# A change to a kernel

A Trainium2 kernel in raw Bass. Each change is traced through the code before it is run; then its result is given, and at the end why.

## The inputs

From the reference program:

~~~python
D_MODEL = 1024
BATCH = 1
SEQ = 1024
DEPTH = 2
DEC_BATCH = 1
DEC_SEQ = 64
PAST_LEN = 512
CHUNK = 64
WIDTH_A = 512
WIDTH_B = 512
MIX_WIDTH = WIDTH_A + WIDTH_B
SSM_GROUP_CH = 16
SSM_GROUPS = WIDTH_A // SSM_GROUP_CH
SSM_STATE = 64
POOL_WINDOWS = (2, 4, 8, 16)
POOL_GROUPS = len(POOL_WINDOWS)
POOL_GROUP_CH = WIDTH_B // POOL_GROUPS
POOL_HIST = max(POOL_WINDOWS) - 1
D_FF = 4 * D_MODEL
RMS_EPS = 1e-5
DT_MIN = 1e-3
DT_MAX = 1e-1
kernel_name = "s5_pool_hybrid_stream_step"
_drawn_inputs = setup_inputs
def setup_inputs(seed: int = 0) -> dict:
    key = jax.random.key(seed)
    ks = jax.random.split(key, 24)
    f32 = jnp.float32
    nrm = lambda k, s, sc: jax.random.normal(k, s, f32) * sc
    n_idx = jnp.arange(SSM_STATE, dtype=f32)
    lam_re = -0.5 + 0.01 * jax.random.normal(ks[5], (DEPTH, SSM_GROUPS, SSM_STATE), f32)
    lam_im = math.pi * n_idx[None, None, :] + 0.01 * jax.random.normal(ks[6], (DEPTH, SSM_GROUPS, SSM_STATE), f32)
    log_dt = jax.random.uniform(ks[7], (DEPTH, SSM_GROUPS), f32, math.log(DT_MIN), math.log(DT_MAX))
    return {
        "x_prompt": nrm(ks[0], (BATCH, SEQ, D_MODEL), 1.0),
        "x_sample": nrm(ks[1], (DEC_BATCH, DEC_SEQ, D_MODEL), 1.0),
        "state_ssm_re": nrm(ks[2], (DEPTH, DEC_BATCH, SSM_GROUPS, SSM_STATE), 0.1),
        "state_ssm_im": nrm(ks[3], (DEPTH, DEC_BATCH, SSM_GROUPS, SSM_STATE), 0.1),
        "state_pool": nrm(ks[4], (DEPTH, DEC_BATCH, POOL_HIST, WIDTH_B), 1.0),
        "g_mix": 1.0 + nrm(ks[8], (DEPTH, D_MODEL), 0.02),
        "g_ffn": 1.0 + nrm(ks[9], (DEPTH, D_MODEL), 0.02),
        "w_in": nrm(ks[10], (DEPTH, D_MODEL, MIX_WIDTH), D_MODEL ** -0.5),
        "ssm_lambda_re": lam_re,
        "ssm_lambda_im": lam_im,
        "ssm_log_dt": log_dt,
        "ssm_b_re": nrm(ks[11], (DEPTH, SSM_GROUPS, SSM_STATE, SSM_GROUP_CH), (2 * SSM_GROUP_CH) ** -0.5),
        "ssm_b_im": nrm(ks[12], (DEPTH, SSM_GROUPS, SSM_STATE, SSM_GROUP_CH), (2 * SSM_GROUP_CH) ** -0.5),
        "ssm_c_re": nrm(ks[13], (DEPTH, SSM_GROUPS, SSM_GROUP_CH, SSM_STATE), (2 * SSM_STATE) ** -0.5),
        "ssm_c_im": nrm(ks[14], (DEPTH, SSM_GROUPS, SSM_GROUP_CH, SSM_STATE), (2 * SSM_STATE) ** -0.5),
        "ssm_d": nrm(ks[15], (DEPTH, WIDTH_A), 1.0),
        "w_glu": nrm(ks[16], (DEPTH, WIDTH_A, WIDTH_A), WIDTH_A ** -0.5),
        "w_pool": nrm(ks[17], (DEPTH, POOL_GROUPS, POOL_GROUP_CH, POOL_GROUP_CH), POOL_GROUP_CH ** -0.5),
        "pool_scale": 1.0 + nrm(ks[18], (DEPTH, WIDTH_B), 0.05),
        "w_out": nrm(ks[19], (DEPTH, MIX_WIDTH, D_MODEL), MIX_WIDTH ** -0.5),
        "w_ff1": nrm(ks[20], (DEPTH, D_MODEL, D_FF), D_MODEL ** -0.5),
        "w_ff2": nrm(ks[21], (DEPTH, D_FF, D_MODEL), D_FF ** -0.5),
        "g_final": 1.0 + nrm(ks[22], (D_MODEL,), 0.02),
    }
def setup_inputs(seed=0):
    import zlib
    import numpy as np
    out = dict(_drawn_inputs(seed))
    spreads = {}
    factors = {'ssm_lambda_re': 3.14, 'ssm_c_re': 3.127, 'ssm_c_im': 3.169, 'g_final': 2.815}
    for name, (base, spread) in spreads.items():
        noise = np.random.default_rng([zlib.crc32(name.encode()), seed]).standard_normal(out[name].shape)
        drawn = base * np.exp(spread * noise) if base else spread * noise
        out[name] = __import__('jax').numpy.asarray(drawn.astype(out[name].dtype))
    for name, factor in factors.items():
        out[name] = (out[name] * factor).astype(out[name].dtype)
    return out
~~~

## The kernel

This version passes the check below. Parts that the changes do not touch are left out, as marked.

~~~python
from contextlib import ExitStack
import numpy as np
import concourse.bass as bass
from concourse import mybir
F32 = mybir.dt.float32
F32R = mybir.dt.float32r
ALU = mybir.AluOpType
ACT = mybir.ActivationFunctionType
P = 128
DM = 1024
LAYERS = 2
SEQ, DSEQ = 1024, 64
BLK = 8
JP, JS = SEQ // BLK, DSEQ // BLK
J = JP + JS
JW = J + 1
T = BLK * J
KD = DM // P
KA = 4
DFF = 4 * DM
GROUPS, CH, ST = 32, 16, 64
# ... lines 22 to 25 left out
B_WIN, B_WOB, B_GLU, B_WOA, B_FF = 0, 8, 12, 14, 18
FFC = DFF // P // KD
NB = B_FF
NSRC = B_FF + 2 * KD * FFC
NC = 2 * FFC
HT = T // 4
PT = 2 * HT
OPS = 14 + KD
# ... lines 34 to 40 stand in the diff
T_WIN, T_POOL, T_WOB, T_GLU, T_WOA, T_FF = 0, 8, 12, 20, 24, 32
NT = T_FF
# ... lines 43 to 51 left out
L_FFN, L_NEXT, L_SCALE, NLP = 0, 8, 16, 20
# ... lines 53 to 87 left out
def hybrid_trunk(nc, x_in, w_blocks, w_pool, prep_in, gain0, layer_in, dstate_in,
                 y_out, pool_out, ssm_out):
    x_hist = nc.dram_tensor("x_kept", (KD, P, T), F32, kind="Internal").ap()
# ... lines 91 to 97 left out
    with ExitStack() as ctx:
# ... lines 99 to 103 left out
        def sem(name):
            return ctx.enter_context(nc.semaphore(name))
# ... lines 106 to 116 left out
        H = KD * T
        hhi = at("h_high", H, [P, KD, T], F32R)
# ... lines 119 to 123 left out
        bhi = at("b_high", H, [P, 7, KA, HT], F32R)
        blo = at("b_low", H + 7 * KA * HT, [P, 7, KA, HT], F32R)
        F = H + 14 * KA * HT
        tf = at("t_sums", F, [P, 4, HT])
        u2 = at("u2", F, [P, HT])
        u3 = at("u3", F + HT, [P, HT])
        b1 = at("b1", F + 4 * HT, [P, PT])
        p1 = at("p1", F + 4 * HT, [P, HT])
        s1sum = at("s1", F + 6 * HT, [P, 512])
# ... lines 133 to 195 left out
        last_sq = at("last_squares", E, [P, 2, PT])
        A = R + 6144
        rms = at("rms", A, [P, T])
        late = at("dve_products_late", A, [P, 4, 4 * J])
        tr = at("work_r", A + 1088, [P, T])
        ts = at("work_s", A + 2176, [P, T])
        hr = at("hidden_r", A + 1088, [P, 2, PT])
        hsq = at("hidden_squares", A + 2176, [P, 2, PT])
        S = A + 3264
        ones = at("ones", S, [P, P])
        g0 = at("gain_0", S + 128, [P, KD])
        lp = at("layer_params", S + 136, [P, NLP])
        rmag = at("decay", S + 160, [P, GP])
# ... lines 209 to 215 stand in the diff
        wlo_made = sem("wlo_made")
        tile_done = sem("tile_done")
        tile_free = sem("tile_free")
# ... lines 219 to 224 left out
        sq_made = sem("sq_made")
        first_added = sem("first_added")
        sq_added = sem("sq_added")
        hhi_made = sem("hhi_made")
        h_made = sem("h_made")
        x_kept = sem("x_kept_s")
        rstd = sem("rstd")
        ones_set = sem("ones_set")
        dve = sem("dve_step")
# ... lines 234 to 276 left out
        b1_made = sem("b1_made")
        bhi_made = sem("bhi_made")
# ... lines 279 to 284 stand in the diff
        op_lo = sem("op_lo")
        op_done = sem("op_done")
        p1_kept = sem("p1_kept")
        u2_made = sem("u2_made")
        u3_made = sem("u3_made")
        u4_made = sem("u4_made")
        c11_made = sem("c11_made")
        c12_made = sem("c12_made")
        c21_made = sem("c21_made")
        c22_made = sem("c22_made")
        hr_made = sem("hr_made")
        hsq_made = sem("hsq_made")
        f2_free = sem("f2_free")
# ... lines 298 to 303 left out
        def f32(ap):
            return ap.bitcast(F32)
        def halves(tile, flat, also=()):
            yield (tile[:, 0:2, 0:WIDE], flat[:, 0:2 * WIDE].rearrange("p (c n) -> p c n", c=2),
                   *(a[:, 0:2 * WIDE].rearrange("p (c n) -> p c n", c=2) for a in also))
            yield (tile[:, 2, 0:2 * J], flat[:, 2 * WIDE:T], *(a[:, 2 * WIDE:T] for a in also))
        class Steps:
            def __init__(self, eng, semaphore):
                self.eng, self.sem, self.n = eng, semaphore, 0
            def __call__(self, ins):
                ins.then_inc(self.sem, 1)
                self.n += 1
            def wait(self):
                if self.n:
                    self.eng.wait_ge(self.sem, self.n)
        def operand(l, n):
            if l == LAYERS - 1 and n >= LOPS - 2:
# ... lines 321 to 327 left out
        def ff_landed(l, n):
            return 16 * (n // 4 + 1 + (l * (NB // 2 + FFB // 4) + NB // 2 if n % 4 < 2 else l * FFB // 4))
        def operand_source(n):
            i = n % OPS
            if i >= 14:
# ... lines 333 to 347 stand in the diff
        KERNELS = {9: 0, 11: 1, 12: 2, 14: 3}
        block = ctx.enter_context(nc.Block())
        @block.sync
        def _(sp):
            def fetch(b):
                l, n = divmod(b, NB)
                if b > 1:
                    sp.wait_ge(wlo_made, b - 1)
                if l and n < 2:
                    sp.wait_ge(op_lo, LOPS - 6 + 2 * n)
# ... lines 358 to 360 left out
            def fetch_ff(l, n):
# ... lines 362 to 370 left out
                first = l * NSRC + B_FF + 16 * (cc // 2)
# ... lines 372 to 404 left out
            for l in range(LAYERS):
                LB, LT = l * NB, l * NT
# ... lines 407 to 444 left out
        def _(pe):
# ... lines 446 to 498 left out
            def drives(l, q):
# ... lines 500 to 504 left out
                for g in range(4):
# ... lines 506 to 508 left out
                    for ri in range(2):
                        for gl in range(2):
                            mm = pe.matmul(out[ST * gl:ST * gl + ST, ri * J:(ri + 1) * J],
# ... lines 512 to 520 left out
            for l in range(LAYERS):
                LB, LT = l * NB, l * NT
                def first_tiles():
# ... lines 524 to 526 left out
                    for k in range(KD):
# ... lines 528 to 531 left out
                        mm = products(0, 0, k, k, hhi, hlo, k == 0, k == KD - 1)
                        if k == KD - 1:
                            mm.then_inc(tile_done, 1)
# ... lines 535 to 537 left out
                        if k:
                            products(1, 1, k - 1, k - 1, hhi, hlo, k == 1, False)
                    products(1, 1, KD - 1, KD - 1, hhi, hlo, False, True).then_inc(tile_done, 1)
                if l == 0:
                    first_tiles()
                for t in range(0 if l else 2, KD):
# ... lines 544 to 550 stand in the diff
                        if t == 1 and k == 1:
                            sum_part(2 * l, 0)
# ... lines 553 to 555 left out
                    product(t % 2, t % 2, 0, KD, hhi, hlo, ready)
# ... lines 557 to 566 left out
                for i in range(KA):
# ... lines 568 to 570 left out
                    for c, (a, b) in enumerate(CHUNKS):
                        out = ps[i % 2][:, c, 0:(b - a) * J].rearrange("p (t j) -> p t j", j=J)
                        pe.matmul(out[:, :, 0:JP], wp[:, k, :], ub[:, k, a:b, 2:2 + JP], start=True, stop=True)
                        mm = pe.matmul(out[:, :, JP:J], wp[:, k, :], ub[:, k, a:b, JP + 4:J + 4],
# ... lines 575 to 584 left out
                def carry(q):
# ... lines 586 to 592 left out
                    for u in range(4 * q, 4 * q + 4, 2):
# ... lines 594 to 599 left out
                        for i in range(2):
                            for ri in range(2):
                                for gl in range(2):
                                    rows = slice(ST * gl, ST * gl + ST)
                                    mm = pe.matmul(sm[gl][:, i * J:(i + 1) * J], cy[rows, u + i, ri, :],
# ... lines 605 to 633 left out
                for n in range(2):
                    tile_at(LT + T_GLU + n)
# ... lines 636 to 644 left out
                for n in range(KD):
                    half_tile(B_WOA, T_WOA, n, yah, yal, None if n else lambda k: pe.wait_ge(ya_made, l * KA + k + 1))
                pe.wait_ge(carry_free, l * GP + GP)
                L = l * LOPS
# ... lines 649 to 671 stand in the diff
                    wh, wl = operand(l, OPS * p + 14 + t)
# ... lines 673 to 679 stand in the diff
                    return mm
                for p in range(2 * NC):
# ... lines 682 to 693 left out
                    hid = KA * (2 * NC * l + p)
# ... lines 695 to 703 stand in the diff
                    pe.wait_ge(hid_made, hid + 3)
# ... lines 705 to 707 left out
                    for t in range(2):
# ... lines 709 to 715 stand in the diff
                        if l == 0 and t == 6 and p in KERNELS:
                            kernels(1, KERNELS[p])
            def last_products(i, ks):
                _, m, cols, out = last_tile(i)
                wh, wl = operand(1, LOPS - KD + m)
                for k in ks:
                    for n, (wt, xt) in enumerate(((wh, ghi), (wh, glo), (wl, ghi))):
                        mm = pe.matmul(out, wt[:, k * P:(k + 1) * P], xt[:, k, cols.start - PT:cols.stop - PT],
                                       start=(k == HID_ORDER[0] and n == 0), stop=(k == HID_ORDER[-1] and n == 2))
                return mm
            u = 4 * NC * LAYERS - 2
            hid = KA * (2 * NC * LAYERS - 1)
            pe.wait_ge(u4_made, u + 2)
            pe.wait_ge(c22_made, u + 2)
            pe.wait_ge(c21_made, u + 2)
            pe.wait_ge(c12_made, u + 1)
# ... lines 732 to 741 left out
            for i in range(4, 2 * KD):
                if i == 5:
                    pe.wait_ge(c12_made, u + 2)
                if i >= 6:
                    pe.wait_ge(last_free, i - 5)
                if i < KD:
                    pe.wait_ge(op_lo, LAYERS * LOPS - KD + i + 1)
# ... lines 749 to 753 left out
        def _(act):
            act.sem_inc(small_free, 2)
            def split_hi(b):
                act.wait_ge(raw_landed[b % 2], 16 * (b // NB * (NB // 2 + FFB // 4) + b % NB // 2 + 1))
                act.activation(w_parts(b)[0], raw[:, b % 2, :], ACT.Copy).then_inc(whi_made, 1)
            def ahead(b, last_tile):
                if b < LAYERS * NB:
# ... lines 761 to 774 stand in the diff
                    n = SM["sum", phase, c]
                    act.wait_ge(small_done, n + 1)
                    act.activation(rms[:, a * J:b * J], sm[n % 2][:, 0:(b - a) * J], ACT.Sqrt,
                                   scale=1.0 / DM, bias=eps_col[:, :]).then_inc(small_free, 1)
            def turns(l, q):
# ... lines 780 to 787 left out
                for ri in range(2):
                    n = SM["turn", l, q, ri]
                    act.wait_ge(small_done, n + 1)
                    act.activation(d.bt[:, :, ri, :], sm[n % 2][:, :].rearrange("p (g n) -> p g n", n=P),
                                   ACT.Copy).then_inc(small_free, 1)
# ... lines 793 to 858 left out
            for l in range(LAYERS):
                LB, LT = l * NB, l * NT
# ... lines 861 to 945 left out
                for m in range(KA):
                    act.wait_ge(tile_done, LT + T_GLU + m + 1)
                    for pt_, out in halves(ps[m % 2], (tr, ts)[m % 2][:, :]):
                        ins = act.activation(out, pt_, ACT.Sigmoid)
                    ins.then_inc(sig_made, 1)
                    if m % 2:
                        ahead(LB + B_GLU + m // 2 + 2, LT + T_GLU + m)
                    act.wait_ge(tile_free, LT + T_GLU + m + 1 + 2)
                    act.activation(yah[:, m, :], ya[:, m, :], ACT.Copy).then_inc(yah_made, 1)
                L = l * LOPS
                FT = 2 * NC * KD * l
                def high(n):
                    p, i = divmod(n, OPS)
                    if l == LAYERS - 1 and n >= LOPS - 2:
                        act.wait_ge(op_done, L + LOPS - KD)
                    elif n >= RING:
                        act.wait_ge(op_done, L + n - RING + 1)
                    else:
                        act.wait_ge(tile_done, LT + T_FF - (2 if n < 2 else 0))
                    if i < 14:
                        j, k = divmod(i, 7)
                        u = 2 * (2 * NC * l + p) + j
                        if k in (0, 3, 5):
# ... lines 969 to 995 stand in the diff
                    act.wait_ge(hr_made, n + 1)
                    if n > 1:
                        act.wait_ge(hid_made, n - 1)
# ... lines 999 to 1015 stand in the diff
                    high(n)
                for p in range(2 * NC):
# ... lines 1018 to 1028 stand in the diff
                                hidden_squares(u - 1, 1)
                                hidden_squares(u - 1, 0)
                        late_unit = p == 0 and j == 0
# ... lines 1032 to 1037 stand in the diff
                        if late_unit:
                            roots(2 * l + 1, (0, 1))
# ... lines 1040 to 1042 left out
                    if l and p == 2 * NC - 1:
                        high(LOPS - 2)
                        high(LOPS - 1)
                        break
                    if p == 0:
                        roots(2 * l + 1, (2,))
# ... lines 1049 to 1055 stand in the diff
                        if l == 0:
                            if p == ANGLES and t == 0:
# ... lines 1058 to 1060 left out
                            if p in DRIVES and t == 3:
                                turns(1, DRIVES[p])
# ... lines 1063 to 1073 stand in the diff
                            if t > 2:
                                act.wait_ge(sq_added, 21 + t - 2)
                            act.activation(last_sq[:, t % 2, :] if t else rms[:, 0:PT], x[:, t, 0:PT],
                                           ACT.Square).then_inc(sq_made, 1)
            for i in range(2 * KD):
                c, m, cols, _ = last_tile(i)
                act.wait_ge(last_free, i + 1)
                if m > 2:
                    act.wait_ge(sq_added, 28 + 7 * c + m - 2)
                act.activation(((tr, ts)[m % 2] if m else rms)[:, cols], x[:, m, cols], ACT.Square).then_inc(sq_made, 1)
# ... lines 1084 to 1091 left out
        def _(v):
# ... lines 1093 to 1104 left out
            def low_h(m, n, gain):
                v.wait_ge(hhi_made, n + 1)
                v.scalar_tensor_tensor(hlo[:, m, :], x[:, m, :], gain[:, m:m + 1], f32(hhi[:, m, :]),
                                       ALU.mult, ALU.subtract).then_inc(h_made, 1)
# ... lines 1109 to 1376 left out
            for l in range(LAYERS):
                LB, LT = l * NB, l * NT
                def win_a(t):
# ... lines 1380 to 1382 left out
                    for pt_, out, r in halves(ps[t % 2], (tr, ts)[t % 2][:, :], (rms[:, :],)):
                        ins = v.tensor_tensor(out, pt_, r, ALU.mult)
# ... lines 1385 to 1391 left out
                def win_b(t):
# ... lines 1393 to 1401 left out
                    for ch, (a, b) in (((0, 2), (0, 6)), ((2, 3), (6, 8))):
                        nt = (b - a) // (ch[1] - ch[0])
                        src = ps[t % 2][:, ch[0]:ch[1], 0:nt * J].rearrange("p c (t j) -> p c t j", j=J)
                        r = rms[:, a * J:b * J].rearrange("p (c t j) -> p c t j", t=nt, j=J)
                        dst = ub[:, k, a:b, :].rearrange("p (c t) j -> p c t j", t=nt)
                        for f, g in ((slice(0, JP), slice(2, JP + 2)), (slice(JP, J), slice(JP + 4, J + 4))):
                            ins = v.tensor_tensor(dst[:, :, :, g], src[:, :, :, f], r[:, :, :, f], ALU.mult)
                    ins.then_inc(tile_free, 1)
                    v.wait_ge(tile_free, LT + t + 1 + 2)
                    for n, e in ((0, JP), (1, J + 2)):
                        ins = v.tensor_copy(hist[:, k, :, n, :], ub[:, k, :, e:e + 2])
                    ins.then_inc(hist_made, 1)
                    if l:
                        split_lo(LB + t + 2)
                def y_b(i):
                    k = KA - 1 - i
                    v.wait_ge(ybh_made, l * KA + i + 1)
                    for pt_, out, hi in halves(ps[i % 2], ybl[:, k, :], (f32(ybh[:, k, :]),)):
# ... lines 1420 to 1429 stand in the diff
                    add_to_x(LT + T_WOB + m, m)
                    if m % 2 and m < 7:
# ... lines 1432 to 1540 left out
                L = l * LOPS
                def ff_weights(n):
# ... lines 1543 to 1545 left out
                    wa, wb = ff_raw(2 * (j % 2)), ff_raw(2 * (j % 2) + 1)
                    a11, a12, a21, a22 = wa[:, 0:512], wa[:, 512:1024], wb[:, 0:512], wb[:, 512:1024]
                    if i < 14 and k == 0:
                        for b in (8 * p + 2 * j, 8 * p + 2 * j + 1):
                            v.wait_ge(raw_landed[b % 4], ff_landed(l, b))
                        if u:
                            v.wait_ge(op_lo, L + n + 1 - (3 if j else 11 if n else 4))
                        v.tensor_tensor(s1sum[:, :], a21, a22, ALU.add).then_inc(s_made, 1)
                        v.wait_ge(s_made, 4 * u + 1)
                        v.tensor_tensor(a21, a11, a21, ALU.subtract).then_inc(s_made, 1)
                    v.wait_ge(op_hi, L + n + 1)
                    hi, lo = operand(l, n)
                    v.tensor_tensor(lo, operand_source(n), f32(hi), ALU.subtract).then_inc(op_lo, 1)
                    if i < 14 and k == 0:
                        v.wait_ge(s_made, 4 * u + 2)
                        v.wait_ge(op_lo, L + n + 1)
                        v.tensor_tensor(a11, s1sum[:, :], a11, ALU.subtract).then_inc(s_made, 1)
                    if i < 14 and k == 3:
                        v.wait_ge(s_made, 4 * u + 3)
# ... lines 1565 to 1579 stand in the diff
                    step.wait()
# ... lines 1581 to 1588 stand in the diff
                    v.tensor_tensor(blo[:, 3:7, k, :], tf[:, :, :], f32(bhi[:, 3:7, k, :]),
                                    ALU.subtract).then_inc(bt_made, 1)
                def product_done(p, j, i):
                    v.wait_ge(op_done, L + OPS * p + 7 * j + i + 1)
                def hr_free(u, i):
                    if u:
# ... lines 1595 to 1635 stand in the diff
                    if i:
                        v.wait_ge(c22_made, u + 1)
                        v.wait_ge(c21_made, u + 1)
                    else:
                        v.wait_ge(c11_made, u + 1)
                        v.wait_ge(c12_made, u + 1)
                    v.scalar_tensor_tensor(hr[:, i, :], hr[:, i, :], 0.0, rms[:, a:a + PT],
                                           ALU.max, ALU.mult).then_inc(hr_made, 1)
                def hidden_low(p, j, i):
# ... lines 1645 to 1647 left out
                    v.tensor_tensor(glo[:, m, :], hsq[:, i, :], f32(ghi[:, m, :]), ALU.subtract).then_inc(hid_made, 1)
                def more(p, i):
# ... lines 1650 to 1673 stand in the diff
                        sum_u4(0, 0)
                        more(0, 4)
                        c21(0, 0)
                        more(0, 5)
                        c12(0, 0)
# ... lines 1679 to 1690 stand in the diff
                        units = ()
                    else:
                        units = (0,)
# ... lines 1694 to 1701 stand in the diff
                        more(p, 7 * j + 3)
                        c22(p, j)
                        sum_u4(p, j)
                        more(p, 7 * j + 4)
# ... lines 1706 to 1709 left out
                        if j == 0:
                            more(p, 5)
                        hidden_low(p, j, 1)
                        if j == 0:
                            more(p, 6)
                        hidden_low(p, j, 0)
                    more(p, 12)
                    more(p, 13)
                    if l and p == 2 * NC - 1:
                        ff_weights(LOPS - 2)
                        ff_weights(LOPS - 1)
                        break
                    for t in range(KD):
                        if p == NC - 1 and t % 2 == 0:
# ... lines 1724 to 1730 stand in the diff
                        if l == 0:
# ... lines 1732 to 1740 left out
                                carry_weights(1, KERNELS[p])
# ... lines 1742 to 1748 stand in the diff
                            last_inverse(0, 2)
                        elif p == NC + 3:
                            outputs(0, PT, t, t + 1)
            for i in range(2 * KD):
                c, m, cols, out = last_tile(i)
                v.wait_ge(last_done, i + 1)
                v.tensor_tensor(x[:, m, cols], out, x[:, m, cols], ALU.add).then_inc(last_free, 1)
                if c and m == 3:
                    last_inverse(2, 3)
                if c and m > 3:
                    outputs(2 * HT, 3 * HT, 2 * (m - 4), 2 * (m - 3))
            last_inverse(3, 4)
            outputs(3 * HT, 4 * HT, 0, KD)
        @block.gpsimd
        def _(pool):
            def add_squares(phase):
                for m in range(1, KD):
                    pool.wait_ge(sq_made, 8 * phase + m + 1)
# ... lines 1767 to 1881 left out
        for wt, k0, n in ((w_out, KA, KD), (w_glu, 0, KA), (w_out, 0, KD)):
# ... lines 1883 to 1934 left out
~~~

## The check

Each version is built for the chip and then run in the instruction-level simulator with its race detector on. The run must end, and the outputs must be finite and agree with the reference within bounds. A version can fail by a data race, a semaphore race, a deadlock, NaN or inf, wrong values, a read of memory that it has not written, or a refusal by the build. The simulator fills memory that was never written with NaN and refuses most reads of bytes that still belong to an earlier tile.

## Change 1, to the kernel above

~~~diff
--- before.py
+++ after.py
@@ -34,7 +34,7 @@
 LOPS = 2 * NC * OPS
 RING = 6
 FFB = 2 * NC * 8
-UNIT = ((0, 0), (4, 2), (5, 1), (1, 0), (3, 2), (6, 1), (2, 0))
+UNIT = ((0, 0), (5, 1), (4, 2), (1, 0), (3, 2), (6, 1), (2, 0))
 WOA_ORDER = (0, 1, 4, 5, 2, 3, 6, 7)
 WOA_READY = {2: 0, 3: 1, 6: 2, 7: 3}
 HID_ORDER = (2, 0, 3, 1)
@@ -209,7 +209,8 @@
         eps_col = at("epsilon", S + 176, [P, 1])
         dd = at("d_and_init", S + 184, [P, ND])
         prep_of = [Prep(l) for l in range(LAYERS)]
-        ps = [ctx.enter_context(nc.psum_tensor(f"tile{i}", [P, 3, 512], F32)) for i in range(2)]
+        tiles = ctx.enter_context(nc.psum_tensor("tile", [P, 6, 512], F32))
+        ps = [tiles[:, 3 * i:3 * i + 3, :] for i in range(2)]
         sm = [ctx.enter_context(nc.psum_tensor(f"small{i}", [P, 512], F32)) for i in range(2)]
         raw_landed = [sem(f"raw_landed{i}") for i in range(4)]
         whi_made = sem("whi_made")
@@ -279,6 +280,9 @@
         thi_made = sem("thi_made")
         t_made = sem("t_made")
         bx_made = sem("bx_made")
+        b11hi_made = sem("b11hi_made")
+        b11_made = sem("b11_made")
+        woa_first = sem("woa_first")
         bt_made = sem("bt_made")
         s_made = sem("s_made")
         op_hi = sem("op_hi")
@@ -333,15 +337,17 @@
                 return ff_raw((i - 14) // 2)[:, 512 * (i % 2):512 * (i % 2) + 512]
             j, k = divmod(i, 7)
             wa, wb = ff_raw(2 * j), ff_raw(2 * j + 1)
-            return (wa[:, 0:512], wa[:, 0:512], wb[:, 0:512], wa[:, 512:1024], s1sum[:, :], wb[:, 512:1024],
+            return (wa[:, 0:512], wb[:, 0:512], wa[:, 0:512], wa[:, 512:1024], s1sum[:, :], wb[:, 512:1024],
                     wa[:, 512:1024])[k]
+        def bank(j, c):
+            return tiles[:, 5 * j + (1 - 2 * j) * c, 0:HT]
         def frames(p):
             return slice(p // NC * PT, p // NC * PT + PT)
         def w_parts(b):
             return whi[:, b % 2, :], wlo[:, b % 2, :]
         def last_tile(i):
             c, m = divmod(i, KD)
-            return c, m, slice(PT + c * HT, PT + c * HT + HT), ps[i % 6 // 3][:, (i + 1) % 3, 0:HT]
+            return c, m, slice(PT + c * HT, PT + c * HT + HT), tiles[:, i % 6, 0:HT]
         ANGLES, DISCRETISED = 1, 2
         ROTATIONS = {3: 0, 4: 1, 5: 2, 6: 3}
         DRIVES = {8: 0, 10: 1, 12: 2, 13: 3}
@@ -544,7 +550,7 @@
                     tile_at(LT + t)
                     block_at(LB + t)
                     if l and t < 2:
-                        pe.wait_ge(f2_free, 2 * NC * KD - 1 + t)
+                        pe.wait_ge(f2_free, 2 * NC * KD)
                     def ready(k):
                         if t == 0:
                             pe.wait_ge(h_made, l * 8 + k + 1)
@@ -649,23 +655,25 @@
                 def unit(p, j):
                     u = 2 * (2 * NC * l + p) + j
                     n0 = OPS * p + 7 * j
-                    for i, (o, bank) in enumerate(UNIT):
+                    for i, (o, c) in enumerate(UNIT):
                         wh, wl = operand(l, n0 + i)
                         pe.wait_ge(op_lo, L + n0 + i + 1)
                         if i == 0:
                             if p == 0:
                                 pe.wait_ge(tile_free, LT + T_FF - 1 + j + 2)
+                            else:
+                                pe.wait_ge(f2_free, KD * (2 * NC * l + p) - 1)
                             if u > 1:
                                 pe.wait_ge(c12_made, u - 1)
-                        if i == 1 and p:
-                            pe.wait_ge(f2_free, KD * (2 * NC * l + p) - 1 + j)
+                        if i == 2 and p:
+                            pe.wait_ge(f2_free, KD * (2 * NC * l + p))
                         if i > 2:
                             pe.wait_ge((p1_kept, u2_made, u3_made, c11_made)[i - 3], u + 1)
                         for k in range(KA):
                             if p % NC == 0 and j == 0 and i < 2:
-                                pe.wait_ge((bx_made, bt_made)[i], KA * (2 * l + p // NC) + k + 1)
+                                pe.wait_ge((b11_made, bt_made)[i], KA * (2 * l + p // NC) + k + 1)
                             for a, (wt, xt) in enumerate(((wh, bhi), (wh, blo), (wl, bhi))):
-                                mm = pe.matmul(ps[j][:, bank, 0:HT], wt[:, k * P:(k + 1) * P], xt[:, o, k, :],
+                                mm = pe.matmul(bank(j, c), wt[:, k * P:(k + 1) * P], xt[:, o, k, :],
                                                start=(k == 0 and a == 0), stop=(k == KA - 1 and a == 2))
                         mm.then_inc(op_done, 1)
                 def ff2(p, t, ks):
@@ -673,7 +681,7 @@
                     for k in ks:
                         for a, (wt, xt) in enumerate(((wh, ghi), (wh, glo), (wl, ghi))):
                             for h in range(2):
-                                mm = pe.matmul(ps[t % 2][:, 1 + h, 0:HT], wt[:, k * P:(k + 1) * P],
+                                mm = pe.matmul(tiles[:, 2 * (t % 3) + h, 0:HT], wt[:, k * P:(k + 1) * P],
                                                xt[:, k, h * HT:h * HT + HT],
                                                start=(k == HID_ORDER[0] and a == 0),
                                                stop=(k == HID_ORDER[-1] and a == 2))
@@ -695,9 +703,11 @@
                     u = 2 * (2 * NC * l + p)
                     for t in range(2):
                         pe.wait_ge(op_lo, L + OPS * p + 14 + t + 1)
-                        pe.wait_ge(u4_made, u + t + 1)
-                        pe.wait_ge(c22_made, u + t + 1)
-                        pe.wait_ge(c21_made, u + t + 1)
+                        if t == 0:
+                            pe.wait_ge(c12_made, u + 1)
+                        else:
+                            pe.wait_ge(c22_made, u + 2)
+                            pe.wait_ge(u4_made, u + 2)
                         if t == 0:
                             pe.wait_ge(hid_made, hid + 2)
                         ff2(p, t, HID_ORDER[0:2])
@@ -709,7 +719,10 @@
                         ff2(p, t, HID_ORDER[3:4]).then_inc(op_done, 1)
                     for t in range(2, KD):
                         pe.wait_ge(op_lo, L + OPS * p + 14 + t + 1)
-                        pe.wait_ge(f2_free, KD * (2 * NC * l + p) + t - 1)
+                        if t == 2:
+                            pe.wait_ge(c12_made, u + 2)
+                        else:
+                            pe.wait_ge(f2_free, KD * (2 * NC * l + p) + t - 2)
                         ff2(p, t, HID_ORDER).then_inc(op_done, 1)
                         if l == 0 and t == 3 and p in DRIVES:
                             turns(1, DRIVES[p])
@@ -761,14 +774,12 @@
                     act.wait_ge(tile_done, last_tile + 1)
                     split_hi(b)
             def finish(m, phase, gain, keep):
+                act.activation(hhi[:, m, :], x[:, m, :], ACT.Copy, scale=gain[:, m:m + 1]).then_inc(hhi_made, 1)
                 if m > 2:
                     act.wait_ge(sq_added, 7 * (phase - 1) + m - 2)
                 dst = (tr, ts)[m % 2] if m else rms
                 act.activation(dst[:, :], x[:, m, :], ACT.Square).then_inc(sq_made, 1)
-                if gain is not None:
-                    act.activation(hhi[:, m, :], x[:, m, :], ACT.Copy, scale=gain[:, m:m + 1]).then_inc(hhi_made, 1)
-                if keep is not None:
-                    act.dma_start(keep, x[:, m, :]).then_inc(x_kept, 16)
+                act.dma_start(keep, x[:, m, :]).then_inc(x_kept, 16)
             def roots(phase, parts=range(3)):
                 for c in parts:
                     a, b = CHUNKS[c]
@@ -969,27 +980,36 @@
                             b = 8 * p + 2 * j + k // 5
                             act.wait_ge(raw_landed[b % 4], ff_landed(l, b))
                         else:
-                            act.wait_ge(s_made, 4 * u + {1: 3, 2: 2, 4: 1, 6: 4}[k])
+                            act.wait_ge(s_made, 4 * u + {1: 2, 2: 3, 4: 1, 6: 4}[k])
                     else:
                         b = 8 * p + 4 + (i - 14) // 2
                         act.wait_ge(raw_landed[b % 4], ff_landed(l, b))
                     act.activation(operand(l, n)[0], operand_source(n), ACT.Copy).then_inc(op_hi, 1)
-                def b_high(s, k):
+                def b_high_1(s, k):
                     c = 2 * l + s
                     if s:
                         act.wait_ge(op_done, L + OPS * NC - KD)
                         act.wait_ge(c11_made, 2 * (2 * NC * l + NC))
                     if c or k:
                         act.wait_ge(t_made, KA * c + k)
-                    f = slice(PT * s, PT * s + PT)
-                    g1, g2 = (lp[:, L_FFN + i:L_FFN + i + 1] for i in (k, KA + k))
-                    act.activation(b1[:, :], x[:, k, f], ACT.Copy, scale=g1).then_inc(b1_made, 1)
-                    act.activation(bhi[:, 0, k, :], x[:, k, PT * s:PT * s + HT], ACT.Copy, scale=g1)
-                    act.activation(bhi[:, 1:3, k, :], x[:, KA + k, f].rearrange("p (h n) -> p h n", h=2),
-                                   ACT.Copy, scale=g2).then_inc(bhi_made, 1)
+                    act.activation(b1[:, :], x[:, k, PT * s:PT * s + PT], ACT.Copy,
+                                   scale=lp[:, L_FFN + k:L_FFN + k + 1]).then_inc(b1_made, 1)
+                    act.activation(bhi[:, 0, k, :], x[:, k, PT * s:PT * s + HT], ACT.Copy,
+                                   scale=lp[:, L_FFN + k:L_FFN + k + 1]).then_inc(b11hi_made, 1)
+                def b_high_2(s, k):
+                    act.activation(bhi[:, 1:3, k, :],
+                                   x[:, KA + k, PT * s:PT * s + PT].rearrange("p (h n) -> p h n", h=2),
+                                   ACT.Copy, scale=lp[:, L_FFN + KA + k:L_FFN + KA + k + 1]).then_inc(bhi_made, 1)
                 def t_high(s, k):
                     act.wait_ge(t_made, KA * (2 * l + s) + k + 1)
                     act.activation(bhi[:, 3:7, k, :], tf[:, :, :], ACT.Copy).then_inc(thi_made, 1)
+                def keep_p1(p, j):
+                    u = 2 * (2 * NC * l + p) + j
+                    act.wait_ge(op_done, L + OPS * p + 7 * j + 1)
+                    if u:
+                        act.wait_ge(u2_made, u)
+                        act.wait_ge(c11_made, u)
+                    act.activation(p1[:, :], bank(j, 0), ACT.Copy).then_inc(p1_kept, 1)
                 def hidden_squares(u, i):
                     n = 2 * u + (1 - i)
                     m = u % 2 + 2 * i
@@ -999,17 +1019,22 @@
                     act.activation(hsq[:, i, :], hr[:, i, :], ACT.Square).then_inc(hsq_made, 1)
                     act.activation(ghi[:, m, :], hr[:, i, :], ACT.Square).then_inc(hsq_made, 1)
                 for i, m in enumerate(WOA_ORDER):
-                    act.wait_ge(tile_free, LT + T_WOA + i + 1 + 2)
+                    act.wait_ge(woa_first, KD * l + i + 1)
                     if i in WOA_READY:
-                        b_high(0, WOA_READY[i])
-                    if i > 2:
-                        act.wait_ge(sq_added, 7 * 2 * l + i - 2)
-                    act.activation(((tr, ts)[i % 2] if i else rms)[:, :], x[:, m, :], ACT.Square).then_inc(sq_made, 1)
+                        if i < 7:
+                            b_high_1(0, WOA_READY[i])
+                        b_high_2(0, WOA_READY[i])
                     if i in (1, 3):
                         ahead(LB + B_WOA + i // 2 + 2, LT + T_WOA + i)
                     if i in WOA_READY:
                         t_high(0, WOA_READY[i])
                     if i == 6:
+                        b_high_1(0, 3)
+                    act.wait_ge(tile_free, LT + T_WOA + i + 1 + 2)
+                    if i > 2:
+                        act.wait_ge(sq_added, 7 * 2 * l + i - 2)
+                    act.activation(((tr, ts)[i % 2] if i else rms)[:, :], x[:, m, :], ACT.Square).then_inc(sq_made, 1)
+                    if i == 5:
                         high(0)
                         high(1)
                 for n in range(2, RING):
@@ -1018,11 +1043,8 @@
                     for j in range(2):
                         u = 2 * (2 * NC * l + p) + j
                         n = OPS * p + 7 * j
-                        act.wait_ge(op_done, L + n + 1)
-                        if u:
-                            act.wait_ge(u2_made, u)
-                            act.wait_ge(c11_made, u)
-                        act.activation(p1[:, :], ps[j][:, 0, 0:HT], ACT.Copy).then_inc(p1_kept, 1)
+                        if j == 0:
+                            keep_p1(p, 0)
                         for i in range(5):
                             high(n + RING + i)
                             if p == 0 and j == 1 and i == 2:
@@ -1032,6 +1054,8 @@
                         if not late_unit:
                             hidden_squares(u, 1)
                         high(n + RING + 5)
+                        if j == 0:
+                            keep_p1(p, 1)
                         if not late_unit:
                             hidden_squares(u, 0)
                         high(n + RING + 6)
@@ -1049,7 +1073,8 @@
                     for t in range(KD):
                         n = OPS * p + 14 + t + RING
                         if p == NC - 1 and t % 2 == 0:
-                            b_high(1, t // 2)
+                            b_high_1(1, t // 2)
+                            b_high_2(1, t // 2)
                             t_high(1, t // 2)
                         if n < LOPS:
                             high(n)
@@ -1063,11 +1088,14 @@
                             if p in KERNELS and t == 6:
                                 kernels(1, KERNELS[p])
                             if p == 2 * NC - 1:
+                                if t == 6:
+                                    act.wait_ge(op_done, LOPS - 2)
+                                    split_hi(NB)
                                 act.wait_ge(f2_free, KD * p + t + 1)
                                 finish(t, 2, lp[:, L_NEXT:L_NEXT + KD], x_hist[t])
-                                if t in (5, 7):
-                                    act.wait_ge(op_done, LOPS - 7 + t)
-                                    split_hi(NB + t // 2 - 2)
+                                if t == 7:
+                                    act.wait_ge(op_done, LOPS)
+                                    split_hi(NB + 1)
                         elif p == NC + 1:
                             if t == 0:
                                 act.wait_ge(f2_free, FT + NC * KD)
@@ -1420,10 +1448,12 @@
                         ins = v.scalar_tensor_tensor(out, pt_, lp[:, L_SCALE + k:L_SCALE + k + 1], hi,
                                                      ALU.mult, ALU.subtract)
                     ins.then_inc(tile_free, 1)
-                def add_to_x(n, m):
+                def add_to_x(n, m, first=None):
                     v.wait_ge(tile_done, n + 1)
-                    for pt_, xt in halves(ps[n % 2], x[:, m, :]):
+                    for i, (pt_, xt) in enumerate(halves(ps[n % 2], x[:, m, :])):
                         ins = v.tensor_tensor(xt, pt_, xt, ALU.add)
+                        if first and i == 0:
+                            ins.then_inc(first, 1)
                     ins.then_inc(tile_free, 1)
                 def wob(m):
                     v.wait_ge(x_back[m], 16 * (l + 1))
@@ -1565,15 +1595,23 @@
                         v.wait_ge(op_lo, L + n + 1)
                         v.tensor_tensor(a12, a12, a11, ALU.subtract).then_inc(s_made, 1)
                 def b_low(s, k):
+                    b_low_1(s, k)
+                    b_low_2(s, k)
+                def b_low_1(s, k):
                     c = KA * (2 * l + s) + k
-                    f = slice(PT * s, PT * s + PT)
                     x1 = x[:, k, PT * s:PT * s + HT]
-                    x2 = x[:, KA + k, f].rearrange("p (h n) -> p h n", h=2)
-                    g1, g2 = (lp[:, L_FFN + i:L_FFN + i + 1] for i in (k, KA + k))
                     v.wait_ge(b1_made, c + 1)
                     if c:
                         v.wait_ge(bt_made, c)
                     tt(tf[:, 0, :], b1[:, HT:PT], b1[:, 0:HT], ALU.subtract)
+                    v.wait_ge(b11hi_made, c + 1)
+                    v.scalar_tensor_tensor(blo[:, 0, k, :], x1, lp[:, L_FFN + k:L_FFN + k + 1], f32(bhi[:, 0, k, :]),
+                                           ALU.mult, ALU.subtract).then_inc(b11_made, 1)
+                def b_low_2(s, k):
+                    c = KA * (2 * l + s) + k
+                    f = slice(PT * s, PT * s + PT)
+                    x2 = x[:, KA + k, f].rearrange("p (h n) -> p h n", h=2)
+                    g2 = lp[:, L_FFN + KA + k:L_FFN + KA + k + 1]
                     step(v.scalar_tensor_tensor(tf[:, 2, :], x2[:, 1, :], g2, b1[:, HT:PT], ALU.mult, ALU.subtract))
                     step.wait()
                     step(v.scalar_tensor_tensor(tf[:, 1, :], x2[:, 1, :], g2, tf[:, 0, :], ALU.mult, ALU.subtract))
@@ -1581,8 +1619,6 @@
                     v.scalar_tensor_tensor(tf[:, 3, :], x2[:, 0, :], g2, tf[:, 1, :], ALU.mult,
                                            ALU.subtract).then_inc(t_made, 1)
                     v.wait_ge(bhi_made, c + 1)
-                    step(v.scalar_tensor_tensor(blo[:, 0, k, :], x1, g1, f32(bhi[:, 0, k, :]), ALU.mult, ALU.subtract))
-                    step.wait()
                     v.scalar_tensor_tensor(blo[:, 1:3, k, :], x2, g2, f32(bhi[:, 1:3, k, :]), ALU.mult,
                                            ALU.subtract).then_inc(bx_made, 1)
                     v.wait_ge(thi_made, c + 1)
@@ -1595,41 +1631,41 @@
                         v.wait_ge(hsq_made, 2 * (2 * u - 1 - i) + 2)
                 def sum_u2(p, j):
                     u = 2 * (2 * NC * l + p) + j
-                    product_done(p, j, 1)
+                    product_done(p, j, 2)
                     v.wait_ge(p1_kept, u + 1)
                     if u:
                         v.wait_ge(c12_made, u)
-                    v.tensor_tensor(u2[:, :], ps[j][:, 2, 0:HT], p1[:, :], ALU.add).then_inc(u2_made, 1)
+                    v.tensor_tensor(u2[:, :], bank(j, 2), p1[:, :], ALU.add).then_inc(u2_made, 1)
                 def sum_u3(p, j):
                     u = 2 * (2 * NC * l + p) + j
-                    product_done(p, j, 2)
+                    product_done(p, j, 1)
                     v.wait_ge(u2_made, u + 1)
                     if u:
                         v.wait_ge(c21_made, u)
-                    v.tensor_tensor(u3[:, :], ps[j][:, 1, 0:HT], u2[:, :], ALU.add).then_inc(u3_made, 1)
+                    v.tensor_tensor(u3[:, :], bank(j, 1), u2[:, :], ALU.add).then_inc(u3_made, 1)
                 def c11(p, j):
                     u = 2 * (2 * NC * l + p) + j
                     product_done(p, j, 3)
                     hr_free(u, 0)
-                    v.tensor_tensor(hr[:, 0, 0:HT], ps[j][:, 0, 0:HT], p1[:, :], ALU.add).then_inc(c11_made, 1)
+                    v.tensor_tensor(hr[:, 0, 0:HT], bank(j, 0), p1[:, :], ALU.add).then_inc(c11_made, 1)
                 def sum_u4(p, j):
                     u = 2 * (2 * NC * l + p) + j
-                    v.tensor_tensor(u2[:, :], ps[j][:, 2, 0:HT], u2[:, :], ALU.add).then_inc(u4_made, 1)
+                    v.tensor_tensor(u2[:, :], bank(j, 2), u2[:, :], ALU.add).then_inc(u4_made, 1)
                 def c22(p, j):
                     u = 2 * (2 * NC * l + p) + j
                     product_done(p, j, 4)
                     v.wait_ge(u3_made, u + 1)
                     hr_free(u, 1)
-                    v.tensor_tensor(hr[:, 1, HT:PT], ps[j][:, 2, 0:HT], u3[:, :], ALU.add).then_inc(c22_made, 1)
+                    v.tensor_tensor(hr[:, 1, HT:PT], bank(j, 2), u3[:, :], ALU.add).then_inc(c22_made, 1)
                 def c21(p, j):
                     u = 2 * (2 * NC * l + p) + j
                     product_done(p, j, 5)
-                    v.tensor_tensor(hr[:, 1, 0:HT], ps[j][:, 1, 0:HT], u3[:, :], ALU.add).then_inc(c21_made, 1)
+                    v.tensor_tensor(hr[:, 1, 0:HT], bank(j, 1), u3[:, :], ALU.add).then_inc(c21_made, 1)
                 def c12(p, j):
                     u = 2 * (2 * NC * l + p) + j
                     product_done(p, j, 6)
                     v.wait_ge(u4_made, u + 1)
-                    v.tensor_tensor(hr[:, 0, HT:PT], ps[j][:, 0, 0:HT], u2[:, :], ALU.add).then_inc(c12_made, 1)
+                    v.tensor_tensor(hr[:, 0, HT:PT], bank(j, 0), u2[:, :], ALU.add).then_inc(c12_made, 1)
                 def scaled(p, j, i):
                     u = 2 * (2 * NC * l + p) + j
                     a = p // NC * PT
@@ -1650,24 +1686,28 @@
                     if OPS * p + i + RING < LOPS:
                         ff_weights(OPS * p + i + RING)
                 for i, m in enumerate(WOA_ORDER):
-                    add_to_x(LT + T_WOA + i, m)
+                    if i == 7:
+                        b_low_1(0, 3)
+                    add_to_x(LT + T_WOA + i, m, woa_first)
                     if i in (1, 3):
                         split_lo(LB + B_WOA + i // 2 + 2)
                     if i in WOA_READY:
-                        b_low(0, WOA_READY[i])
-                    if i == 6:
+                        if i < 7:
+                            b_low_1(0, WOA_READY[i])
+                        b_low_2(0, WOA_READY[i])
+                    if i == 5:
                         ff_weights(0)
                         ff_weights(1)
                 for n in range(2, RING):
                     ff_weights(n)
                 for p in range(2 * NC):
                     if p == 0:
-                        v.wait_ge(sq_added, 7 * (2 * l + 1))
                         more(0, 0)
+                        more(0, 1)
                         sum_u2(0, 0)
-                        more(0, 1)
                         sum_u3(0, 0)
                         more(0, 2)
+                        v.wait_ge(sq_added, 7 * (2 * l + 1))
                         c11(0, 0)
                         more(0, 3)
                         c22(0, 0)
@@ -1679,12 +1719,12 @@
                         more(0, 6)
                         inverse(2 * l + 1, (0,))
                         more(0, 7)
+                        more(0, 8)
                         sum_u2(0, 1)
+                        sum_u3(0, 1)
                         inverse(2 * l + 1, (1,))
-                        sum_u3(0, 1)
                         scaled(0, 0, 1)
                         scaled(0, 0, 0)
-                        more(0, 8)
                         more(0, 9)
                         hidden_low(0, 0, 1)
                         hidden_low(0, 0, 0)
@@ -1694,8 +1734,8 @@
                     for j in (*units, 1):
                         if p or j == 0:
                             more(p, 7 * j)
+                            more(p, 7 * j + 1)
                             sum_u2(p, j)
-                            more(p, 7 * j + 1)
                             sum_u3(p, j)
                             more(p, 7 * j + 2)
                         c11(p, j)
@@ -1724,7 +1764,7 @@
                             b_low(1, t // 2)
                         v.wait_ge(op_done, L + OPS * p + 14 + t + 1)
                         xt = x[:, t, frames(p)].rearrange("p (h n) -> p h n", h=2)
-                        v.tensor_tensor(xt, ps[t % 2][:, 1:3, 0:HT], xt, ALU.add).then_inc(f2_free, 1)
+                        v.tensor_tensor(xt, tiles[:, 2 * (t % 3):2 * (t % 3) + 2, 0:HT], xt, ALU.add).then_inc(f2_free, 1)
                         more(p, 14 + t)
                         if p == 0 and t == 2:
                             inverse(2 * l + 1, (2,))
@@ -1742,7 +1782,8 @@
                             if p in KERNELS and t == 7:
                                 fix_kernel(1, KERNELS[p])
                             if p == 2 * NC - 1:
-                                low_h(t, 8 + t, lp[:, L_NEXT:L_NEXT + KD])
+                                for m in ((t - 1,) if 0 < t < 7 else (6, 7) if t else ()):
+                                    low_h(m, 8 + m, lp[:, L_NEXT:L_NEXT + KD])
                                 if t in (6, 7):
                                     split_lo(NB + t - 6)
                         elif p == NC + 2 and t == 1:
~~~

### Trace

1. Hunks in the diff's order.
- `UNIT` swaps products 1 and 2.
- `tiles` [P,6,512] replaces two PSUM tensors, and `ps[i]` become slices of it.
- Semaphores `b11hi_made`, `b11_made` and `woa_first` are added.
- `operand_source` swaps entries 1 and 2. `bank(j,c)` is new and `last_tile` uses `tiles[:, i % 6]`.
- Layer 1's first two tiles wait for all of `f2_free`.
- `unit` gets new bank and `f2_free` waits. `ff2` rotates over three bank pairs with new waits.
- `finish` copies `hhi` before it squares.
- `high` swaps its `s_made` values. `b_high` splits in two. `keep_p1` for j=1 moves earlier.
- The WOA loop on ACT starts from `woa_first`, and `high(0)` and `high(1)` move to i=5. `split_hi(NB)` moves.
- DVE: `add_to_x` signals `first`, `b_low` splits, the sums follow the swap, the `sq_added` wait and `more` calls move, the f2 add changes banks, and `low_h` lags by one.

2. PSUM space and mapping. `tiles` is 6 × 2 KiB, and the two `sm` tensors add 4 KiB: exactly 16 KiB, the size per partition, as before. `bank(0,c)` gives 0, 1, 2 and `bank(1,c)` gives 5, 4, 3. Each matmul into `bank(j, c)` writes 272 fp32 in one bank. The f2 add reads two whole banks' starts on DVE with one PSUM input, which is legal.

3. Product swap. Product 1 is `(5, 1)` with source `wb[:, 0:512]`, the changed a21, and product 2 is `(4, 2)` with the changed a11: operand and weight move together. `ff_weights(0)` makes a21 at `s_made` 2 and a11 at 3; `high` waits `{1: 2, 2: 3}`. a11 is overwritten only after its own `op_lo`, which follows `op_hi`. `sum_u2` reads c=2 after product 2, `sum_u3` reads c=1 after waiting for product 1. The PE's later waits, `(p1_kept, u2_made, u3_made, c11_made)` for banks c=0, 2, 1, 0, match their readers.

4. Does the PE still see every B part, now that nothing waits on `bx_made`? Product 0 reads part 0 and waits `b11_made` for each k, which follows `b11hi_made`. Product 1 waits `bt_made` for each k. The write of `blo[:, 1:3]` is ahead of `bt_made` on DVE, a strict FIFO by the Trainium skill's ScalarE/VectorE queue statement. `halves` users already signal only on the last instruction, and the later DVE write follows waits on `bhi_made` and `thi_made`. ACT's parts 1:3 are covered by the DVE wait. The skill warns of stale same-engine reads, not of completions overtaking; nothing printed points to a race here.

5. ff2 banks. t=0..7 use pairs 01, 23, 45, 01, 23, 45, 01, 23. t=0 waits `c12_made` u+1: unit j=0 is fully read, so banks 0 to 2 are free. t=1 needs bank 3, which is j=1, c=2: `c22_made` and `u4_made` u+2. t=2 needs 4 and 5: `c12_made` u+2, after c21 if the omitted DVE lines keep the p=0 order. t=3 waits `f2_free` base+1, the add of t=0; t=7 waits base+5, the add of t=4. These match.

6. Next p. Product 0 writes bank 0, last used by t=6: `f2_free` KD·p−1 covers it, and product 1's bank 1. Product 2 writes bank 2, used by t=7: `i == 2` waits KD·p. Unit j=1 takes banks 5, 4, 3 after that. For layer 1 both win tiles wait all adds, since banks 2 and 3 belong one to each `ps`. At the end, tiles 0 to 2 need `c12_made` u+1, 3 needs c22/u4, 4 needs c21, 5 waits `c12_made` u+2, and i≥6 waits for the add of i−6.

7. Is half of x enough for `b_high_1(0, k)`? The first half of `halves` covers two chunks; with three chunks over 1088 columns and `WIDE` three blocks of 136, that is 816 columns, above PT=544. WOA order gives m=4 at i=2, 5 at 3, 6 at 6, 7 at 7; the early `b_high_1(0, 3)` at i=6 reads m=3, added at i=5. The squares still wait `tile_free`.

8. Does the WOA loop deadlock? i=6: ACT sends b1, part 0 and parts 1:3; DVE makes t; `t_high` follows; then `b_high_1(0, 3)` with `t_made` at 3. DVE at i=7 takes `b_low_1(0, 3)`, then the add, which gives `woa_first` 8; ACT sends `b_high_2(0, 3)`. i=5: ACT squares, then `high(0)` waits `tile_done` LT+30, which tile i=5 meets. `high(1)` needs `s_made` 2, made before DVE waits for `op_hi`. Blocks 16 and 17 were split by i=3. The fetch waits of the first FF blocks are omitted.

9. Aliases. `p1` is `b1[:, 0:HT]`. Product 0 may now finish before `b_low_2(0, 3)`. That function reads only `b1[:, HT:PT]`; the read of the lower half precedes `b11_made`. No overlap. `u2` and `u3` alias `tf`, whose last reader increments `bt_made`; the PE's product 1 waits for it, and `sum_u2` waits for product 2. The moved `sq_added` wait guards `hr`, which aliases `tr`; its first writer `c11` still follows.

10. Early `keep_p1(p, 1)`. It waits for unit 1's product 0, `u2_made` and `c11_made` of unit 0. PE needs `op_lo` n0+8, produced by `more(p, 1)`, whose `high` was issued earlier. For p=0, DVE's `more(0, 6)` needs `high(12)` after `keep_p1(0, 1)`; product 7 needs only `c11_made` and earlier values, so it runs. `more(0, 8)` needs `high(14)`, `op_done` L+9, also free. `sum_u2(0, 1)` follows `p1_kept` 2. `high(15)` precedes the hidden squares that wait for `scaled`. No cycle.

11. Layer turn. `low_h` covers m=0..5 at t=1..6 and 6, 7 at t=7. `split_hi(NB)` waits LOPS−2 before DVE's `split_lo(NB)` at t=6; NB+1 waits LOPS. `hhi` writes follow `f2_free`, so B readers are done. `hlo` writes only become later. `finish` has one printed caller, with gain and keep given.

12. Forecast: every changed wait meets its reader. The riskiest new access is `keep_p1` writing over `b1` once product 0 no longer waits for all parts, closed by `tt(tf[:, 0, :], b1[:, HT:PT], b1[:, 0:HT], ...)` standing ahead of `b11_made`. What remains is the omitted fetch lines and other users of `ps`. A pass is expected.

Verdict before the run: it passes the check (chance of passing: 85 in 100).

### Result

The version failed with a data race.

~~~text
RaceCondition: Single-core race (core 0)
READ(x_49) without proper synchronization with prior op WRITE(x_49) which is DVE instruction #412, but this READ is only synchronized with DVE instructions through #409.
Prior Instruction I-21977 : DVE TensorTensor wait:S[tile_done]>=32 out=[dt.float32@x_49_set+7616:[[8704, 128], [1, 816]]] in=[dt.float32@tile_set+1536:[[3072, 128], [512, 2], [1, 408]], dt.float32@x_49_set+7616:[[8704, 128], [1, 816]]] op=AluOpType.add  update:S[woa_first]++1
Current Instruction I-21979 : DVE TensorScalarPtr out=[dt.float32@t_sums_68_set+544:[[1088, 128], [1, 272]]] in=[dt.float32@x_49_set+7888:[[8704, 128], [1, 272]], dt.float32@layer_params_105_set+7:[[20, 128], [1, 1]], dt.float32@b1_71_set+272:[[544, 128], [1, 272]]] op0=AluOpType.mult reverse0=False op1=AluOpType.subtract reverse1=False apply_transpose=False is_tensor_scalar_addr=False is_scalar_tensor_tensor=True is_tensor_tensor_scan=False negate_second_output=False  update:S[dve_step]++1
~~~

## Trying a fix

The message names two DVE instructions. The prior write is the first half of `add_to_x` for tile 31, m=7: x elements from 7616 = 7·1088, 816 columns, `woa_first`++. The current read starts at 7888 = 7616 + 272, the `x2[:, 1, :]` operand of the first operation in `b_low_2(0, 3)`. Change 1's `if i == 7: b_low_1(0, 3)` put the wait for `b1_made` ahead of that add, and `if i < 7` leaves `b_low_2` at i=7 with no wait before its read of x. Queue order alone does not make the sum visible. DVE must wait until its own first half has completed: `woa_first` at KD·l+8. The turn i=7 is the place. At i=2, 3 and 6 the later `b_low_1` waits for an ACT copy that itself waited for `woa_first`.

~~~diff
--- before.py
+++ after.py
@@ -1695,4 +1695,6 @@
                         if i < 7:
                             b_low_1(0, WOA_READY[i])
+                        else:
+                            v.wait_ge(woa_first, KD * l + KD)
                         b_low_2(0, WOA_READY[i])
                     if i == 5:
~~~

The wait counts the increment of the very write named, and its 816 columns cover the 544 that `b_low_2` reads. The increment is issued earlier on DVE and depends only on `tile_done`, so no cycle arises; the next increment comes after the wait in DVE order. No memory is added. The remaining risk is a second fault hidden so far, in the new bank order or in left-out lines around the layer turn. The printed waits there agree, so a pass is likely. Chance of passing: 80 in 100.

The patched version passed the check.

The run confirms that the wait at i=7 orders the named pair and that no second fault shows in the check; the patched version was not run on a chip. The patch cures the fault and keeps the hoisted `b_low_1(0, 3)`; it gives up only starting `b_low_2(0, 3)` before the first-half add completes. The forecast's "depends only on `tile_done`" is false: in DVE's queue the add also stands behind `b_low_1(0, 3)`'s waits for `b1_made` and `b11hi_made`.

## Why change 1 failed

The rule comes from the message: between two DVE instructions, queue order does not count as synchronization. In the passing kernel `b_low` followed the add, and ACT's `b_high` first waited for `tile_free` of that tile, so `b1_made` carried the order.

On the chip, the Trainium skill's VectorE page measures stale same-engine reads without a semaphore, but says one intervening DVE op removes them. The second-half add intervenes here, so likely only the checker objects; not run on a chip.

The trace in hindsight. Step 8 had the faulty order in hand and left it unchecked for a race; its statements are true. It wrote "DVE at i=7 takes `b_low_1(0, 3)`, then the add, which gives `woa_first` 8; ACT sends `b_high_2(0, 3)`", and tested that order only for deadlock. It did not ask what orders the add before the x that `b_low_2` reads. Listing the waits between `add_to_x(LT + T_WOA + i, m, woa_first)` and the first `step(v.scalar_tensor_tensor(tf[:, 2, :], x2[:, 1, :], ...` shows none: `v.wait_ge(bhi_made, c + 1)` comes only after the three `tf` writes.

Step 7 checked that half of x suffices, with ACT's reads in view, and did not ask what DVE waits for before its own read. Step 4 did recall the stale-read warning but applied it only to `bx_made`; the patched version leaves that hand-over as it is.

Step 9 examined the b1 and `tf` aliases and missed x. Step 12's "every changed wait meets its reader" was false: at i=7 the `b1_made` wait moved ahead of the add and no longer orders it before the read of x. It therefore named the wrong riskiest access, and its "What remains is the omitted fetch lines and other users of `ps`" was false: the unordered read of x stands in printed lines. The bank, `f2_free` and `tile_done` counts of steps 2, 5, 6 and 8 hold on recount.

To carry over. When part of a raw Bass routine is hoisted above a producer on the same engine, check which waits moved with it, and whether the part left behind still has a wait that proves the producer complete before its first read.
